# A change to a kernel

A Trainium2 kernel in raw Bass. Each change is traced through the code before it is run; then its result is given, and at the end why.

## The inputs

From the reference program:

~~~python
D_MODEL = 1024
BATCH = 1
SEQ = 1024
DEPTH = 2
DEC_BATCH = 8
DEC_SEQ = 4
PAST_LEN = 8192
PAGE_SIZE = 128
N_MIXERS = 2
BRANCH = D_MODEL
HEAD_DIM = 128
N_HEADS = BRANCH // HEAD_DIM
HEAD_DK = HEAD_DIM
HEAD_DV = HEAD_DIM
CONV_W = 3
HGRN_CHUNK = 64
N_CONV_LAYERS = (DEPTH + 1) // 2
N_HGRN_LAYERS = DEPTH // 2
RMS_EPS = 1e-6
LOG_F_FLOOR = -20.0
kernel_name = "hybrid_shortconv_hgrn2_decode_step"
_drawn_inputs = setup_inputs
def setup_inputs(seed: int = 0) -> dict:
    key = jax.random.key(seed)
    ks = jax.random.split(key, 11)
    E = BRANCH
    return {
        "x_prompt": jax.random.normal(ks[0], (BATCH, SEQ, D_MODEL), jnp.float32),
        "x_sample": jax.random.normal(ks[1], (DEC_BATCH, DEC_SEQ, D_MODEL), jnp.float32),
        "state_conv": jax.random.normal(ks[2], (N_CONV_LAYERS, DEC_BATCH, CONV_W - 1, E), jnp.float32),
        "state_hgrn": 0.5 * jax.random.normal(ks[3], (N_HGRN_LAYERS, DEC_BATCH, N_HEADS, HEAD_DK, HEAD_DV), jnp.float32),
        "norm_pre": 1.0 + 0.05 * jax.random.normal(ks[4], (DEPTH, D_MODEL), jnp.float32),
        "w_in": jax.random.normal(ks[5], (DEPTH, D_MODEL, 4 * E), jnp.float32) * D_MODEL ** -0.5,
        "conv_w": jax.random.normal(ks[6], (N_CONV_LAYERS, CONV_W, E), jnp.float32) * CONV_W ** -0.5,
        "hgrn_lb_logits": 0.5 * jax.random.normal(ks[7], (N_HGRN_LAYERS, E), jnp.float32),
        "hgrn_onorm": 1.0 + 0.05 * jax.random.normal(ks[8], (N_HGRN_LAYERS, HEAD_DV), jnp.float32),
        "w_out": jax.random.normal(ks[9], (DEPTH, E, D_MODEL), jnp.float32) * E ** -0.5,
        "norm_post": 1.0 + 0.05 * jax.random.normal(ks[10], (DEPTH, D_MODEL), jnp.float32),
    }
def setup_inputs(seed=0):
    import zlib
    import numpy as np
    out = dict(_drawn_inputs(seed))
    spreads = {}
    factors = {}
    for name, (base, spread) in spreads.items():
        noise = np.random.default_rng([zlib.crc32(name.encode()), seed]).standard_normal(out[name].shape)
        drawn = base * np.exp(spread * noise) if base else spread * noise
        out[name] = __import__('jax').numpy.asarray(drawn.astype(out[name].dtype))
    for name, factor in factors.items():
        out[name] = (out[name] * factor).astype(out[name].dtype)
    return out
~~~

## The kernel

This version passes the check below. Parts that the changes do not touch are left out, as marked.

~~~python
from contextlib import ExitStack
import concourse.bass as bass
from concourse import mybir
F32 = mybir.dt.float32
F32R = mybir.dt.float32r
U8 = mybir.dt.uint8
ALU = mybir.AluOpType
ACT = mybir.ActivationFunctionType
AX = mybir.AxisListType
P = 128
HP = P // 2
D = 1024
KT = D // P
NP = 1024
NB, NS = 8, 4
NSAMP = NB * NS
T = NP + NSAMP
CH = T // 3
NCH = 3
# ... lines 20 to 29 left out
HALF = D // 2
# ... lines 31 to 35 left out
PARTS = 4
class Events:
    def __init__(self, sem, names):
        self.sem, self.names = sem, list(names)
# ... lines 40 to 49 left out
    def at(self, round_, name):
        return round_ * len(self.names) + self.index[name] + 1
def build(nc, x_prompt, x_sample, state_conv, state_hgrn, norm_pre, w_in, conv_w, lb_logits, onorm,
          w_out, norm_post, y_prompt, y_sample, conv_p, conv_s, hgrn_p, hgrn_s):
    ctx = ExitStack()
    with ctx:
        def sb(name, shape, dt=F32):
            return ctx.enter_context(nc.sbuf_tensor(name, shape, dt))
        def sem(name):
            return ctx.enter_context(nc.semaphore(name))
        REG = 2 * KT * T
        SLOT = 2 * KH * HT
        reg_a = sb("reg_a", [P, REG], F32R)
        reg_b_at = nc.sbuf_base
        reg_b = sb("reg_b", [P, REG], F32R)
        ARENA = 11800
        arena_at = nc.sbuf_base
        arena = sb("arena", [P, ARENA])
        assert arena_at == reg_b_at + 4 * REG
        wsplit = sb("wsplit", [P, 2, 2, KT, P], F32R)
        wraw = sb("wraw", [P, 2, KT, P])
# ... lines 71 to 80 left out
        def wout_tile(reg, m):
            if m < 2:
                return [wsplit[:, m, i].rearrange("p k c -> p (k c)") for i in range(2)]
            at = 2 * (m - 2) * D
            return [reg[:, at + i * D:at + (i + 1) * D] for i in range(2)]
# ... lines 86 to 142 left out
        r_Q, r_f, r_q, r_kr, r_vr, r_g = [pl.take(T) for _ in range(6)]
# ... lines 144 to 148 left out
        r_tt = sb("r_tt", [P, T // 2])
# ... lines 150 to 158 left out
        r_o = r_kr
# ... lines 160 to 162 left out
        def rows_at(at):
            return arena[:, at:at + D]
        o_x = [rows_at(i * D) for i in range(3)]
        o_n = [rows_at((3 + i) * D) for i in range(2)]
        o_t = rows_at(5 * D + 224 + T)
        o_g = rows_at(8 * T + 64)
        o_tr = [rows_at(8 * T + 64 + (1 + i) * D) for i in range(2)]
        assert 8 * T + 64 + 3 * D <= ARENA
        y_smp = [rows_at(5 * D), o_tr[0]]
        STAGE_AT = (5 * D + 224 + T + D, 8 * T + 64 + 2 * D)
# ... lines 173 to 179 stand in the diff
        x_in = [sem(f"x_in{i}") for i in range(3)]
# ... lines 181 to 186 stand in the diff
                         + [f"b{g}{s}" for g in range(3) for s in "abc"]
                         + ["d0", "d1", "d2", "e0", "e1", "e2", "qb0", "as0"])
        S_AN = Events(sem("start_act_norm"), ["sq", "sd"])
        S_AT = Events(sem("start_act_split"), ["hi"])
        S_DN = Events(sem("start_dve_norm"), ["rs", "xn"])
        S_DT = Events(sem("start_dve_split"), ["ta", "tb"])
        S_LO = Events(sem("start_dve_lo"), ["lo"])
# ... lines 194 to 199 left out
        F_DVE = Events(sem("first_dve"), ["st", "cw", "a0", "a1", "a2", "last", "o"])
# ... lines 201 to 206 left out
        C_DVE = Events(sem("conv_dve"), [n.format("a") for n in PAIR] + ["u0", "u10", "u11", "st", "cw", "a0", "a1", "a2", "last"]
# ... lines 208 to 211 left out
        y_done, w_used, part_done, part_moved = sem("y_done"), sem("w_out_used"), sem("part_done"), sem("part_moved")
# ... lines 213 to 215 left out
        V_TR = Events(sem("turn_dve"), ["ga", "gb", "lo"])
        A_TR = Events(sem("turn_act"), ["hi"])
# ... lines 218 to 221 left out
        S_STG = Events(sem("sample_stage_act"), ["hi", "lo"])
# ... lines 223 to 225 left out
        PR = Events(sem("rec_pe"), ["vt", "dg", "kst", "L8", "L16", "us", "os", "L32", "L64",
                                    "kt", "u", "o0", "o1"])
        VR = Events(sem("rec_dve"), ["lb", "v3", "qc", "k", "fa", "f", "tt", "g4", "g3", "ri", "i3", "i2", "i1", "kq",
# ... lines 229 to 231 left out
        AR = Events(sem("rec_act"), ["gc", "vh", "vt", "kts", "os", "sqs", "kt", "sq0", "sq1", "sd"])
        pool_rec, pool_one, am_zero = sem("rec_pool"), sem("gate_ones"), sem("am_zero")
        E_ACT = Events(sem("last_head_act"), ["fa", "k", "qc"])
        ot_done, o_rdy, o_hi, o_lo = sem("ot_done"), sem("o_rdy"), sem("o_hi"), sem("o_lo")
# ... lines 236 to 241 left out
        NW2, NW3 = NW1 + KT, NW1 + 5 * KT
        LOADED = 2 * (KT - 1)
        G_IN2 = 4 * NQ
        G_OUT2 = G_IN2 + 4 * KT * NCH
# ... lines 246 to 250 left out
            return w[:, bass.ds(col, P)].rearrange("(k p) c -> p k c", p=P)
        def emptied(n):
            return n + 1
# ... lines 254 to 260 stand in the diff
        block = ctx.enter_context(nc.Block())
        @block.sync
        def _(sp):
            def load_w(n, src, slot, half, guard=True):
                if guard:
                    sp.wait_ge(w_lo, n - 1)
                sp.dma_start(wraw[:, slot], src).then_inc(w_in_s[slot], 16)
            def load_input(i):
                r = rows_of(i)
                src = x_prompt[0, i * P:(i + 1) * P, :] if i < 8 else x_sample.rearrange("b s d -> (b s) d")
                sp.dma_start(st_x[i % 3][0:r, :], src).then_inc(x_in[i % 3], 16)
            load_input(0)
            for src, row, n in ((norm_pre, PRE, 2), (norm_post, POST, 2), (conv_w[0], CW, 3), (lb_logits, LBL, 1)):
                sp.dma_start(st_vec[row:row + n * KT, :], src.rearrange("l (k p) -> (l k) p", p=P)).then_inc(vec_in, 16)
            sp.dma_start(st_vec[ONRM:ONRM + 1, :], onorm).then_inc(vec_in, 16)
            sp.dma_start(st_row[0:2 * NB, :], state_conv[0].rearrange("b w c -> (b w) c")).then_inc(cst_in, 16)
            for i in range(9):
                if i >= 3:
                    sp.wait_ge(S_DN.sem, S_DN.at(i - 3, "xn"))
                if i:
                    load_input(i)
                if i == 3:
                    load_w(0, wsrc(w_in[0], 0), 0, 0, False)
# ... lines 284 to 288 left out
            def load_pair(n, side, first=False):
                p = 2 * n + side
                for slot, t in ((0, 1 + 2 * side), (1, 2 * side)):
                    src = wsrc(w_in[0], n * P + (P + COL0[t]))
                    if first:
                        sp.wait_ge(w_lo, 3 + slot)
                    else:
                        sp.wait_ge(W_LO.sem, W_LO.at(p - 1, ("m4", "m3")[slot]))
                    sp.dma_start(wraw[:, slot], src).then_inc(w_in_s[slot], 16)
# ... lines 298 to 302 left out
            def wrows(w, k):
                return w[k * P:(k + 1) * P, :].rearrange("p (k c) -> p k c", k=KT)
# ... lines 305 to 307 left out
            def load_x(i):
                if i >= 3:
                    sp.wait_ge(V_PO.sem, V_PO.at(i - 3, "xn"))
                    sp.wait_ge(stored[i % 3], 16 * (i // 3))
                sp.dma_start(o_x[i % 3][0:rows_of(i), :], x_rows(i, False)).then_inc(xr_in[i % 3], 16)
            for k in range(KT):
                if k < 2:
                    sp.wait_ge(W_LO.sem, W_LO.at(LASTP, ("m4", "m3")[k]))
                load_w(NW1 + k, wrows(w_out[0], k), k % 2, None, k >= 2)
            sp.wait_ge(tail_act, 2)
            sp.dma_start(conv_p[0, 0], c_last18[0:2, :]).then_inc(cout, 16)
            sp.dma_start(conv_s[0].rearrange("b w c -> (b w) c"), c_last18[2:18, :]).then_inc(cout, 16)
            sp.wait_ge(oc_lo, KT)
            sp.wait_ge(cout, 32)
            sp.dma_start(o_g, norm_post[0:1, :].broadcast_to([P, D])).then_inc(g_in, 16)
            QC, FC, VC, ZC = 0, D, 2 * D, 3 * D
            for i in range(TT):
                if i == 0:
                    for first in range(3):
                        load_x(first)
                    load_w(NW2, wsrc(w_in[1], VC), 0, None)
                    load_w(NW2 + 1, wsrc(w_in[1], QC), 1, None)
                sp.wait_ge(V_PO.sem, V_PO.at(i, "x1"))
                sp.dma_start(x1_dram[i * P:i * P + rows_of(i), :], o_x[i % 3][0:rows_of(i), :]).then_inc(stored[i % 3], 16)
                if i + 3 < TT:
                    load_x(i + 3)
            load_w(NW2 + 2, wsrc(w_in[1], FC), 0, None)
            with sp.Fori(1, KT) as j:
# ... lines 336 to 343 stand in the diff
            sp.wait_ge(sp_out, KT * 16)
            sp.wait_ge(o_lo, KT)
            def load_x1(n):
                i = ORDER2[n]
                if n >= 3:
                    sp.wait_ge(stored[n % 3], 48 + 16 * (n // 3))
                sp.dma_start(o_x[n % 3][0:rows_of(i), :], x1_dram[i * P:i * P + rows_of(i), :]).then_inc(xr_in[n % 3], 16)
            load_x1(0)
            sp.dma_start(o_g, norm_post[1:2, :].broadcast_to([P, D])).then_inc(g_in, 16)
            load_x1(1)
            load_x1(2)
            for n in range(TT):
                i = ORDER2[n]
                if n == TT - 1:
                    sp.wait_ge(first_half_x, 1)
                    sp.dma_start(x_rows(i, True)[:, 0:HALF], o_x[n % 3][0:rows_of(i), 0:HALF]).then_inc(stored[n % 3], 16)
                    sp.wait_ge(V_P2.sem, V_P2.at(n, "x"))
                    sp.dma_start(x_rows(i, True)[:, HALF:], o_x[n % 3][0:rows_of(i), HALF:]).then_inc(stored[n % 3], 16)
                    continue
                sp.wait_ge(V_P2.sem, V_P2.at(n, "x"))
                sp.dma_start(x_rows(i, True), o_x[n % 3][0:rows_of(i), :]).then_inc(stored[n % 3], 16)
                if n + 3 < TT:
                    load_x1(n + 3)
            sp.wait_ge(cout, 32)
            for i in range(3):
                sp.wait_ge(stored[i], 96 + 16 * (i == (TT - 1) % 3))
        @block.gpsimd
        def _(pool):
# ... lines 372 to 407 left out
            def spread_v(h):
                pool.wait_ge(VR.sem, VR.at(h, "tt"))
                if h:
                    pool.wait_ge(ot_done, h)
                ones = arena[:, 0:2 * T].rearrange("p (g b n) -> p g b n", g=2, n=B8)[:, :, :, B4 - 1]
                pool.memset(ones, 1.0).then_inc(pool_one, 1)
                pool.wait_ge(VR.sem, VR.at(h, "kq"))
                pool.memset(r_am, 0.0).then_inc(am_zero, 1)
                pool.wait_ge(VR.sem, VR.at(h, "vs"))
                pool.tensor_tensor(kv_stk[0:STK, 0:NB * P].rearrange("p (b v) -> p b v", b=NB),
# ... lines 418 to 439 stand in the diff
            pe.wait_ge(vec_in, 5 * 16)
            nc.tensor.transpose(bank[7][:, 0:65], st_vec[0:65, :], ident[0:65, 0:65]).then_inc(K_PE, 1)
            pe.wait_ge(cst_in, 16)
            for k in range(KT):
                mm = nc.tensor.transpose(bank[6][:, k * 16:(k + 1) * 16], st_row[0:16, k * P:(k + 1) * P],
                                         ident[0:16, 0:16])
                if k < NQ:
                    mm.then_inc(bank_free[k], 1)
# ... lines 448 to 461 left out
            def group(b, w, src, c, use, mid=None):
                pe.wait_ge(bank_free[b], emptied(use))
# ... lines 464 to 470 left out
                mm.then_inc(proj_done, 1)
            def slot(i):
                return [wsplit[:, i, 0], wsplit[:, i, 1]]
            def first_group(g):
                t, q = (g % 2, g // 2) if g < 2 * NQ else (g // NQ, g % NQ)
                b = J0_BANK[g % 4]
                pe.wait_ge(bank_free[g % 4], emptied(g // 4))
                pe.wait_ge(w_lo, t + 1)
                pe.wait_ge(S_LO.sem, S_LO.at(q, "lo"))
# ... lines 480 to 486 left out
                mm.then_inc(proj_done, 1)
# ... lines 488 to 557 left out
            pe.wait_ge(C_DVE.sem, C_DVE.at(KT - 2, "last"))
# ... lines 559 to 566 left out
            def sample_products(k, halves_, w, src, layer, start, stop):
                own = slice(NP, T)
                pe.wait_ge(S_STG.sem, S_STG.at(layer, "lo"))
                for b, half in halves_:
# ... lines 571 to 574 left out
                    def low():
                        return nc.tensor.matmul(bank[b][0:NSAMP, :], src[0][:, k, own], w[1][:, cols],
                                                start=False, stop=stop, skip_group_check=True)
# ... lines 578 to 584 left out
            def products(k, halves_, w, src, i, start, stop):
                r = rows_of(i)
                if i == TT - 1:
                    return sample_products(k, halves_, w, src, 0 if src is o0 else 1, start, stop)
                for side, terms in ((0, (0, 1)), (1, (0,))):
                    for b, half in halves_:
                        for wi in terms:
                            mm = nc.tensor.matmul(bank[b][0:r, :], src[side][:, k, i * P:i * P + r],
                                                  w[wi][:, half * HALF:(half + 1) * HALF],
                                                  start=(start and side == 0 and wi == 0), stop=(stop and side == 1))
                return mm
# ... lines 596 to 639 left out
            h1, o1 = planes(reg_a), planes(reg_b)
            def tokens(c, n=P):
                return slice(c * P, c * P + n)
            def level(h, m):
# ... lines 644 to 649 left out
                else:
                    for i in range(2 * CK):
                        at, rows = i * HP, slice(i % 2 * HP, (i % 2 + 1) * HP)
# ... lines 653 to 661 left out
            def rec(h, s, last):
# ... lines 663 to 673 left out
                    nc.tensor.transpose(bank[7][0:STK, 128:256], r_vt[:, CK * P:CK * P + STK], ident[:, :]).then_inc(PR.now("vt"), 1)
                elif s == 3:
                    pe.wait_ge(VR.sem, VR.at(h, "vs"))
                    for i in range(2 * CK):
                        at, rows = i * HP, slice(i % 2 * HP, (i % 2 + 1) * HP)
# ... lines 679 to 686 left out
                elif s == 6:
# ... lines 688 to 692 left out
                    pe.wait_ge(AR.sem, AR.at(h, "vt"))
# ... lines 694 to 696 left out
                    mm.then_inc(PR.now("us"), 1)
# ... lines 698 to 706 left out
                    mm.then_inc(PR.now("os"), 1)
# ... lines 708 to 713 left out
                elif s == 8:
# ... lines 715 to 717 left out
                    mm.then_inc(PR.now("kt"), 1)
                elif s == 9:
                    pe.wait_ge(AR.sem, AR.at(h, "kt"))
# ... lines 721 to 723 left out
                    mm.then_inc(PR.now("u"), 1)
                elif s == 10:
                    pe.wait_ge(VR.sem, VR.at(h, f"s{CK - 1}"))
                    for c in range(CK):
# ... lines 728 to 731 left out
                        if c % 4 == 3:
                            mm.then_inc(PR.now(f"o{c // 4}"), 1)
            def tile(n, s, use):
                pe.wait_ge(w_lo, n + 1)
                for c in range(NCH):
                    yield lambda c=c, mid=None: group(c, slot(s), h1, c, use, mid)
            for n, (i, c) in enumerate(FIRST):
                pe.wait_ge(w_lo, NW2 + i + 1)
                if i == 0:
                    pe.wait_ge(V_TR.sem, V_TR.at((2, 5, 8)[c], "lo"))
# ... lines 742 to 745 left out
            def iteration(j, last):
                base = NW2 - 1 + 4 * j
                for t in range(4):
                    runs = list(tile(base + t, (1 + t) % 2, bank_use(base + t)))
                    for c in range(NCH):
                        runs[c](mid=(lambda: rec(j - 1, MID, last)) if 3 * t + c == 7 else None)
                        rec(j - 1, 3 * t + c, last)
# ... lines 753 to 790 stand in the diff
            for n, i in enumerate(ORDER2):
                b = 2 * (n % 4)
                where = ((b, 0), (b + 1, 1))
# ... lines 794 to 797 left out
                if n == TT - 1:
                    for half in range(2):
                        for k in range(KT):
                            mm = products(k, where[half:half + 1], wout_tile(reg_a, k), o1, i, k == 0, k == KT - 1)
                        mm.then_inc(y_done, 1)
                    continue
                if i >= PARTS:
                    for k in range(KT - 1):
                        products(k, where, wout_tile(reg_a, k), o1, i, k == 0, False)
                if n == 0:
                    pe.wait_ge(o_lo, KT)
                    pe.wait_ge(w_lo, NW3 + KT)
                products(KT - 1, where, wout_tile(reg_a, KT - 1), o1, i, i < PARTS, True).then_inc(y_done, 1)
        @block.scalar
        def _(act):
            A = nc.scalar.activation
            def split_hi(s, half, used, dst=None):
                act.wait_ge(w_in_s[s], (half + LOADED) * 16)
                act.wait_ge(proj_done, used)
                A(wsplit[:, s, 0] if dst is None else dst, wraw[:, s], ACT.Copy).then_inc(w_hi, 1)
            def normalise(i):
# ... lines 819 to 825 left out
                A(small[0:r, 16 + i:17 + i], small[0:r, i:i + 1], ACT.Sqrt, bias=eps[0:r, :],
                  scale=1.0 / D).then_inc(S_AN.now("sd"), 1)
            def first_hi(t):
                act.wait_ge(w_in_s[t % 2], 16 * (t // 2 + 1))
                if t >= 2:
                    act.wait_ge(proj_done, 2 * NQ - 1 + t % 2)
                A(wsplit[:, t % 2, 0], wraw[:, t % 2], ACT.Copy).then_inc(w_hi, 1)
            def token_hi(q):
# ... lines 834 to 837 left out
                ins.then_inc(S_AT.now("hi"), 1)
            us = c_u[:, UL:].rearrange("p (b s) -> p b s", b=NB)
            def first_v(q):
                act.wait_ge(proj_done, 2 * q + 1)
# ... lines 842 to 846 left out
                ins.then_inc(bank_free[b], 1)
# ... lines 848 to 1025 left out
                        act.wait_ge(VR.sem, VR.at(h, "qc"))
# ... lines 1027 to 1064 left out
            def rec(h, s, last):
# ... lines 1066 to 1075 left out
                elif s == 1:
                    if last is None:
                        act.wait_ge(V_TR.sem, V_TR.at(TT - 1, "lo"))
# ... lines 1079 to 1081 left out
                    act.wait_ge(PR.sem, PR.at(h, "vt"))
                    A(v_stk[0:STK, :], bank[7][0:STK, P:2 * P], ACT.Copy).then_inc(AR.now("vh"), 1)
                    for half in range(2):
                        ins = A(r_vt[:, half * 512:(half + 1) * 512], bank[5 + half][:, :], ACT.Copy)
                    ins.then_inc(AR.now("vt"), 1)
                    if last is not None:
                        turn_hi(last)
                elif s == 5:
                    act.wait_ge(PR.sem, PR.at(h, "kst"))
                    act.wait_ge(pool_rec, h + 1)
                    A(kv_stk[0:STK, CK * P:], bank[7][0:STK, 0:P], ACT.Copy).then_inc(AR.now("kts"), 1)
                elif s == 6:
                    act.wait_ge(PR.sem, PR.at(h, "os"))
                    A(r_os[:, :], bank[7][:, 0:P], ACT.Copy).then_inc(AR.now("os"), 1)
                    act.wait_ge(AR.sem, AR.at(h, "os"))
                    A(bank[7][:, P:2 * P], r_os[:, :], ACT.Square,
                      accum_out=small[:, CK:CK + 1]).then_inc(AR.now("sqs"), 1)
# ... lines 1099 to 1101 left out
                elif s == 8:
                    act.wait_ge(PR.sem, PR.at(h, "kt"))
                    for half in range(2):
                        ins = A(r_kt[:, half * 512:(half + 1) * 512], bank[5 + half][:, :], ACT.Copy)
                    ins.then_inc(AR.now("kt"), 1)
                elif s == 10:
                    act.wait_ge(PR.sem, PR.at(h, "o1"))
                    for half in range(2):
                        A(r_sq[:, half * 512:(half + 1) * 512], bank[3 + half][:, :], ACT.Square).then_inc(AR.now(f"sq{half}"), 1)
                    act.wait_ge(VR.sem, VR.at(h, "r1"))
                    A(small[:, 16:17 + CK], small[:, 0:CK + 1], ACT.Sqrt, bias=eps[:, :], scale=1.0 / P).then_inc(AR.now("sd"), 1)
# ... lines 1113 to 1115 left out
            for n, (i, c) in enumerate(FIRST):
                if n == 6:
                    for k in range(3):
                        act.wait_ge(stored[k], 48)
                    act.wait_ge(V_TR.sem, V_TR.at(TT - 1, "lo"))
                if n:
                    evac("vqf"[i], c, G_IN2 + n + 1, None)
                if n == 4:
                    split_hi(0, (NW2 + 2) // 2 + 1, G_IN2 + 5)
                if n == 5:
                    split_hi(1, (NW2 + 3) // 2 + 1, G_IN2 + 6)
            def iteration(j, last):
                for t, kind in enumerate("qzvf"):
                    for c in range(NCH):
                        if c == 0:
                            split_hi(t % 2, 2 * j + (NW2 + t) // 2 + 1, G_IN2 - 3 + 3 * t + 12 * j)
                        evac(kind, c, G_IN2 - 3 + 3 * t + c + 1 + 12 * j, j - 1)
                        rec(j - 1, 3 * t + c, last)
            iteration(1, None)
            with act.Fori(2, KT) as j:
                iteration(j, j - 2)
# ... lines 1137 to 1166 stand in the diff
                i = ORDER2[n]
                r = rows_of(i)
                if n >= 2:
                    act.wait_ge(V_P2.sem, V_P2.at(n - 2, "ms"))
# ... lines 1171 to 1174 left out
                for half in range(2):
                    act.wait_ge(y_done, TT + n + 1 + (half if n == TT - 1 else 0))
                    if i < PARTS:
                        act.wait_ge(V_Y.sem, V_Y.at(i, f"y{half}"))
                    if i == TT - 1:
                        act.wait_ge(S_SUM.sem, S_SUM.at(1, f"y{half}"))
                        src = y_smp[1][:, half * HALF:(half + 1) * HALF]
                    else:
                        src = o_part(i, half) if i < PARTS else bank[2 * (n % 4) + half]
                    square(src[0:r, :], o_n[n % 2][:, half * HALF:(half + 1) * HALF], A_P2,
# ... lines 1185 to 1193 left out
        def _(dve):
            V = nc.vector
            def split_lo(count, s, dst=None, hi=None):
                dve.wait_ge(w_hi, count)
                d, h = (wsplit[:, s, 1], wsplit[:, s, 0]) if dst is None else (dst, hi)
                V.tensor_tensor(d, wraw[:, s], h.bitcast(F32), ALU.subtract).then_inc(w_lo, 1)
# ... lines 1200 to 1205 left out
            V.tensor_tensor(st_lb[:, 0], cst[:, LBL:LBL + KT], cst[:, LBL:LBL + KT], ALU.subtract).then_inc(K_DVE, 1)
# ... lines 1207 to 1215 left out
            def token_lo(q):
                dve.wait_ge(S_AT.sem, S_AT.at(q, "hi"))
# ... lines 1218 to 1310 left out
            def block_lo(p, *names):
                for name in names:
                    dve.wait_ge(W_HI.sem, W_HI.at(p, name))
                    hi, lo = w_block(name)
# ... lines 1315 to 1362 left out
            def conv_o_lo(k):
                dve.wait_ge(oc_hi, k + 1)
                hi, lo = planes(reg_a)
                V.tensor_tensor(lo[:, k], o_raw[:, k * T:(k + 1) * T], hi[:, k].bitcast(F32), ALU.subtract).then_inc(oc_lo, 1)
            def out_lo(k):
                hi, lo = [w.rearrange("p (k c) -> p k c", k=KT) for w in wout_tile(reg_b, k)]
                split_lo(NW1 + k + 1, k % 2, lo, hi)
# ... lines 1370 to 1455 left out
            def scaled_y(n, r, V_ev, A_ev, sources, x_ready, split=False):
                for half in range(2):
# ... lines 1458 to 1460 left out
                    part = slice(half * HALF, (half + 1) * HALF)
# ... lines 1462 to 1470 left out
                part = slice(HALF if split else 0, D)
# ... lines 1472 to 1477 left out
                    dve.wait_ge(A_TR.sem, A_TR.at(i - 2, "hi"))
                    dve.wait_ge(V_TR.sem, V_TR.at(i - 2, "lo"))
# ... lines 1480 to 1488 left out
                dve.wait_ge(A_TR.sem, A_TR.at(i, "hi"))
# ... lines 1490 to 1521 left out
            def level(h, m):
                dve.wait_ge(VR.sem, VR.at(h, f"u{m // 2}"))
                dve.wait_ge(PR.sem, PR.at(h, f"L{m}"))
# ... lines 1525 to 1537 left out
                elif m >= 32:
                    for i in range(64 // m):
                        rows, cols = slice(2 * i * m, (2 * i + 1) * m), slice((2 * i + 1) * m, (2 * i + 2) * m)
# ... lines 1541 to 1553 left out
            def prepare(h, final=False):
                V.tensor_copy(lbh[:, :].unsqueeze(2), lb[:, :, bass.ds(h, 1)]).then_inc(VR.now("lb"), 1)
                for c in range(NCH):
                    dve.wait_ge(bank_free[c], emptied(bank_use(NW2) + 3 + 4 * h))
                V.tensor_copy(r_vt[:, CK * P:CK * P + STK].rearrange("p (g t) -> p g t", g=3),
                              r_vr[:, NP:].unsqueeze(1).broadcast_to([P, 3, NSAMP])).then_inc(VR.now("v3"), 1)
                if final:
                    dve.wait_ge(E_ACT.sem, E_ACT.at(0, "fa"))
                else:
                    V.tensor_copy(r_Q, r_q).then_inc(VR.now("qc"), 1)
                    dve.wait_ge(VR.sem, VR.at(h, "lb"))
                    V.tensor_scalar(r_K, r_kr, lbh[:, 1:2], None, ALU.mult).then_inc(VR.now("k"), 1)
                    V.tensor_scalar(r_f, r_f, lbh[:, 1:2], lbh[:, 0:1], ALU.mult, ALU.add).then_inc(VR.now("fa"), 1)
                    dve.wait_ge(VR.sem, VR.at(h, "fa"))
                V.tensor_scalar(r_f, r_f, F_FLOOR, None, ALU.max).then_inc(*VR.many(*(("qc", "k", "fa", "f") if final else ("f",))))
                dve.wait_ge(VR.sem, VR.at(h, "f"))
                V.tensor_tensor(r_tt[:, :], every(r_f, 2, 0), every(r_f, 2, 1), ALU.mult).then_inc(VR.now("tt"), 1)
            def gate(h):
                dve.wait_ge(ot_done, h + 1)
                for a, b, src in ((0, 512, bank[5][:, :]), (512, NP, bank[6][:, :])):
                    V.scalar_tensor_tensor(r_o[:, a:b], src, cst[:, ONRM:ONRM + 1], r_g[:, a:b], ALU.mult, ALU.mult)
                grouped = bank[7][:, 256:256 + P].rearrange("p (g n) -> p g n", g=NG)[:, :, 0:GR]
                V.scalar_tensor_tensor(r_o[:, NP:].rearrange("p (g n) -> p g n", g=NG), grouped, cst[:, ONRM:ONRM + 1],
                                       r_g[:, NP:].rearrange("p (g n) -> p g n", g=NG), ALU.mult, ALU.mult).then_inc(o_rdy, 1)
            def turn_lo(h):
# ... lines 1579 to 1591 stand in the diff
                    V.tensor_tensor(gq[7], t2, t3, ALU.mult).then_inc(VR.now("g4"), 1)
                    V.tensor_tensor(gk[0], f1, t1, ALU.mult)
                    V.tensor_tensor(gq[6], f6, t2, ALU.mult).then_inc(VR.now("g3"), 1)
                    dve.wait_ge(VR.sem, VR.at(h, "g3"))
# ... lines 1596 to 1602 left out
                    V.tensor_tensor(gq[2], gq[1], f2, ALU.mult).then_inc(VR.now("i2"), 1)
                    dve.wait_ge(VR.sem, VR.at(h, "i2"))
                    V.tensor_tensor(gk[4], gk[5], f5, ALU.mult).then_inc(VR.now("i1"), 1)
                elif s == 1:
# ... lines 1607 to 1612 stand in the diff
                    third = slice(2 * NSAMP, 3 * NSAMP)
                    V.tensor_tensor(v_stk[third, :], bank[7][third, P:2 * P], v_stk[third, :].bitcast(F32),
                                    ALU.subtract).then_inc(VR.now("vl"), 1)
                    V.tensor_copy(r_vt[0:NSAMP, CK * P:], bank[7][0:NSAMP, P:2 * P]).then_inc(VR.now("vs"), 1)
                    if last is not None and not final:
                        turn_lo(last)
                elif s == 3:
                    dve.wait_ge(PR.sem, PR.at(h, "dg"))
# ... lines 1621 to 1647 left out
                elif 5 <= s <= 6:
                    if s == 5:
                        dve.wait_ge(AR.sem, AR.at(h, "kts"))
                        second = slice(NSAMP, 2 * NSAMP)
                        V.tensor_tensor(kv_stk[second, CK * P:], bank[7][second, 0:P],
                                        kv_stk[second, CK * P:].bitcast(F32), ALU.subtract).then_inc(VR.now("kl"), 1)
# ... lines 1654 to 1659 stand in the diff
                    tot = r_tt[:, NP // 2:].rearrange("p (b two) -> p b two", two=2)[:, :, 0]
                    V.tensor_tensor(st, st, tot.unsqueeze(2).broadcast_to([P, NB, P]), ALU.mult).then_inc(VR.now("ss"), 1)
                    dve.wait_ge(VR.sem, VR.at(h, "ss"))
# ... lines 1663 to 1666 left out
                elif s == 9:
                    dve.wait_ge(PR.sem, PR.at(h, "u"))
# ... lines 1669 to 1679 left out
                elif s == 10:
                    for half in range(2):
                        dve.wait_ge(AR.sem, AR.at(h, f"sq{half}"))
                        V.tensor_reduce(small[:, 4 * half:4 * half + 4], r_sq[:, half * 512:(half + 1) * 512]
                                        .rearrange("p (c v) -> p c v", c=4), AX.X, ALU.add).then_inc(VR.now(f"r{half}"), 1)
                    dve.wait_ge(AR.sem, AR.at(h, "sd"))
# ... lines 1686 to 1694 left out
            def evac(kind, c, j):
                sig, buf = (q_sig, r_q) if kind == "q" else (z_sig, r_g)
                cols = slice(c * CH, (c + 1) * CH)
                dve.wait_ge(sig, 3 * j + (c + 1))
                V.scalar_tensor_tensor(buf[:, cols], buf[:, cols], QSCALE if kind == "q" else 1.0, bank[c][:, 0:CH],
                                       ALU.mult, ALU.mult).then_inc(bank_free[c], 1)
# ... lines 1701 to 1707 left out
            def iteration(j, last):
                prepare(j - 1)
                for t, kind in enumerate("qzvf"):
                    for c in range(NCH):
# ... lines 1712 to 1715 left out
                        rec(j - 1, 3 * t + c, last)
                        if c == 0:
                            split_lo(4 * j + (NW2 + t + 1), t % 2)
            iteration(1, None)
# ... lines 1720 to 1728 stand in the diff
            for n, i in enumerate(ORDER2):
                r = rows_of(i)
                if n:
# ... lines 1732 to 1735 left out
                if i < PARTS:
                    dve.wait_ge(y_done, TT + n + 1)
                    dve.wait_ge(part_moved, 2 * i + 2)
                    for half in range(2):
                        V.tensor_tensor(o_part(i, half), o_part(i, half), sources[half][:, :],
                                        ALU.add).then_inc(V_Y.now(f"y{half}"), 1)
                    sources = [o_part(i, half) for half in range(2)]
                scaled_y(n, r, V_P2, A_P2, sources, 48 + 16 * (n // 3 + 1), n == TT - 1).then_inc(V_P2.now("x"), 1)
_INS = ["x_prompt", "x_sample", "state_conv", "state_hgrn", "norm_pre", "w_in", "conv_w", "hgrn_lb_logits",
        "hgrn_onorm", "w_out", "norm_post"]
_OUTS = [(1, NP, D), (NB, NS, D), (1, 1, 2, D), (1, NB, 2, D), (1, 1, KT, P, P), (1, NB, KT, P, P)]
# ... lines 1747 to 1761 left out
~~~

## The check

Each version is built for the chip and then run in the instruction-level simulator with its race detector on. The run must end, and the outputs must be finite and agree with the reference within bounds. A version can fail by a data race, a semaphore race, a deadlock, NaN or inf, wrong values, a read of memory that it has not written, or a refusal by the build. The simulator fills memory that was never written with NaN and refuses most reads of bytes that still belong to an earlier tile. The race detector takes semaphore waits and drains, with what follows from them, as order. Queue order serves between TensorE's matmuls and transposes, except in the row-tile case below; on another engine it does not order a compute instruction's write after an earlier compute instruction's read, whatever the distance. It also counts as data races, when nothing orders them, two engines on one PSUM bank and 32-partition quadrant, reads included; two matmuls from different row tiles of one tiling mode into one bank and quadrant; and two Pool instructions in which different Q7 cores both read or both write the same 16 partitions, the cores being counted from each operand's start partition. A wait on an engine's compute instruction covers its earlier compute instructions. Most reads of SBUF or PSUM bytes last written under another tensor's name are refused, padding included.

## Change 1, to the kernel above

~~~diff
--- before.py
+++ after.py
@@ -173,7 +173,7 @@
         stage = [nc.alloc_sbuf_tensor_at(f"sample_stage{i}", [P, 2 * KT * NSAMP], F32R, offset=arena_at + 4 * at)
                  for i, at in enumerate(STAGE_AT)]
         def o_part(i, half):
-            rows = (r_q, r_vr, wraw[:, 0].rearrange("p k c -> p (k c)"), wraw[:, 1].rearrange("p k c -> p (k c)"))[i]
+            rows = (wraw[:, 0].rearrange("p k c -> p (k c)"), wraw[:, 1].rearrange("p k c -> p (k c)"), r_q, r_vr)[i]
             return rows[:, half * HALF:(half + 1) * HALF]
         bank = [ctx.enter_context(nc.psum_tensor(f"bank{i}", [P, 512], F32)) for i in range(8)]
         x1_dram = nc.dram_tensor("x1_scratch", (T, D), F32, kind="Internal").ap()
@@ -181,6 +181,7 @@
         vec_in, cst_in = sem("vec_in"), sem("cst_in")
         w_in_s = [sem(f"w_loaded{i}") for i in range(2)]
         w_hi, w_lo = sem("w_hi"), sem("w_lo")
+        out_in_q, out_in_v, out_in_f = sem("w_out_in_q"), sem("w_out_in_v"), sem("w_out_in_f")
         proj_done = sem("proj_done")
         bank_free = [sem(f"bank_free{i}") for i in range(4)]
         pool_ev = Events(sem("pool_ev"), ["id0", "id"] + [f"m{m}{s}" for m in MASKED for s in "abc"]
@@ -254,7 +255,11 @@
         def bank_use(n):
             return n - KT
         MID = 6.5
-        SPLIT_OUT = {3: (1, 2), 4: (3,), 5: (4,), 6: (5,), 7: (6,), 8: (7,)}
+        OUT_RAW = (wraw[:, 0], wraw[:, 1], *[r[:, 0:D].rearrange("p (k c) -> p k c", k=KT) for r in (r_q, r_vr, r_f)],
+                   wraw[:, 0], wraw[:, 1], r_q[:, 0:D].rearrange("p (k c) -> p k c", k=KT))
+        SLOT0, SLOT1 = (NW3 // 2 + 1 + LOADED) * 16, ((NW3 + 1) // 2 + 1 + LOADED) * 16
+        OUT_LANDED = ((w_in_s[0], SLOT0), (w_in_s[1], SLOT1), (out_in_q, 16), (out_in_v, 16), (out_in_f, 16),
+                      (w_in_s[0], SLOT0 + 16), (w_in_s[1], SLOT1 + 16), (out_in_q, 32))
         def rows_of(i):
             return P if i < CK else NSAMP
         FIRST = ((0, 0), (0, 1), (1, 0), (1, 1), (0, 2), (1, 2), (2, 0), (2, 1), (2, 2))
@@ -336,8 +341,23 @@
                 for t, col in enumerate((QC, ZC - P, VC, FC)):
                     load_w(NW2 - 1 + t + j * 4, wsrc(w_in[1], j * P + col), (1 + t) % 2, None)
             load_w(NW3 - 1, wsrc(w_in[1], ZC + (KT - 1) * P), 1, None)
-            for k in range(KT):
-                load_w(NW3 + k, wrows(w_out[1], k), k % 2, None)
+            def load_out(k):
+                sp.dma_start(OUT_RAW[k], wrows(w_out[1], k)).then_inc(OUT_LANDED[k][0], 16)
+            for k in range(2):
+                sp.wait_ge(w_lo, NW3 - 1 + k)
+                load_out(k)
+            sp.wait_ge(E_ACT.sem, E_ACT.at(0, "qc"))
+            load_out(2)
+            sp.wait_ge(w_lo, NW3 + 1)
+            load_out(5)
+            sp.wait_ge(PR.sem, PR.at(KT - 1, "vt"))
+            load_out(3)
+            sp.wait_ge(VR.sem, VR.at(KT - 1, "i1"))
+            sp.wait_ge(AR.sem, AR.at(KT - 1, "gc"))
+            load_out(4)
+            for k in (6, 7):
+                sp.wait_ge(w_lo, NW3 + k - 4)
+                load_out(k)
             for i in range(3):
                 sp.wait_ge(stored[i], 48)
             sp.wait_ge(s0_out, KT * 16)
@@ -418,22 +438,8 @@
                                    v_stk[0:STK, :].bitcast(F32).unsqueeze(1).broadcast_to([STK, NB, P]),
                                    bmask[0:STK, :].unsqueeze(2).broadcast_to([STK, NB, P]),
                                    ALU.mult).then_inc(pool_rec, 1)
-            def out_lo(k):
-                hi, lo = [w.rearrange("p (k c) -> p k c", k=KT) for w in wout_tile(reg_a, k)]
-                pool.wait_ge(w_lo, NW3 + k)
-                pool.wait_ge(w_hi, NW3 + k + 1)
-                pool.tensor_tensor(lo, wraw[:, k % 2], hi.bitcast(F32), ALU.subtract).then_inc(w_lo, 1)
-            for h in range(KT - 1):
+            for h in range(KT):
                 spread_v(h)
-            out_lo(0)
-            spread_v(KT - 1)
-            out_lo(1)
-            out_lo(2)
-            pool.wait_ge(o_hi, KT - 1)
-            at = (KT - 2) * 2 * T
-            pool.tensor_tensor(reg_b[:, at + T:at + 2 * T], r_o, reg_b[:, at:at + T].bitcast(F32), ALU.subtract).then_inc(o_lo, 1)
-            for k in range(3, KT):
-                out_lo(k)
         @block.tensor
         def _(pe):
             pe.wait_ge(pool_ev.sem, pool_ev.at(0, "id"))
@@ -753,38 +759,77 @@
             iteration(1, None)
             with pe.Fori(2, KT) as j:
                 iteration(j, j - 2)
-            def part(n, ks):
-                if ks[0] == 0:
-                    if n >= NCH:
-                        pe.wait_ge(part_moved, n - 2)
-                    else:
+            HH, LH, HL = (0, 0), (1, 0), (0, 1)
+            PART_BANK = (0, 1, 2, 3, 0, 1, 2, 0)
+            def terms(n, k, which):
+                i, half = n // 2, n % 2
+                for side, wi in which:
+                    mm = nc.tensor.matmul(bank[PART_BANK[n]][:, :], o1[side][:, k, i * P:(i + 1) * P],
+                                          wout_tile(reg_a, k)[wi][:, half * HALF:(half + 1) * HALF],
+                                          start=(k == 0 and (side, wi) == HH), stop=False, skip_group_check=True)
+                return mm
+            def high(k, which=(HH, LH)):
+                pe.wait_ge(w_hi, NW3 + k + 1)
+                if LH in which:
+                    pe.wait_ge(o_lo, k + 1)
+                else:
+                    pe.wait_ge(o_hi, k + 1)
+                for n in range(NCH):
+                    if k == 0:
                         pe.wait_ge(bank_free[n], emptied(bank_use(NW3)))
-                for k in ks:
-                    mm = products(k, ((n % 3, n % 2),), wout_tile(reg_a, k), o1, n // 2, k == 0, k == KT - 2)
-                if ks[-1] == KT - 2:
-                    mm.then_inc(part_done, 1)
-            def first_parts(*ks):
-                for k in ks:
-                    pe.wait_ge(w_lo, NW3 + k + 1)
+                    terms(n, k, which)
+            def low(k, which=(HL,)):
+                pe.wait_ge(w_lo, NW3 + k + 1)
+                if LH in which:
                     pe.wait_ge(o_lo, k + 1)
-                    for n in range(NCH):
-                        part(n, (k,))
-            others = tuple(range(KT - 1))
-            FILL = {3: (0, 1), 4: (2,), 5: (3,), 6: (4,), 7: (6,)}
-            FILL2 = {9: (3,), 10: (4, 5), 11: (6, 7)}
+                for n in range(NCH):
+                    mm = terms(n, k, which)
+                    if k == KT - 2:
+                        mm.then_inc(part_done, 1)
+            def part(n, moved):
+                pe.wait_ge(part_moved, moved)
+                for k in range(KT - 1):
+                    mm = terms(n, k, (HH, HL, LH))
+                mm.then_inc(part_done, 1)
             runs = list(tile(NW3 - 1, 1, bank_use(NW3 - 1)))
-            for s in range(12):
-                if s < 2:
-                    runs[s]()
-                if s == 7:
-                    rec(KT - 1, MID, KT - 2)
-                    first_parts(5)
-                rec(KT - 1, s, KT - 2)
-                if s == 1:
-                    runs[2]()
-                first_parts(*FILL.get(s, ()))
-                for n in FILL2.get(s, ()):
-                    part(n, others)
+            H = KT - 1
+            for s in range(2):
+                runs[s]()
+                rec(H, s, KT - 2)
+            runs[2]()
+            high(0)
+            low(0)
+            rec(H, 3, KT - 2)
+            for k in (1, 2):
+                high(k)
+                low(k)
+            high(3)
+            high(4)
+            rec(H, 5, KT - 2)
+            high(5)
+            rec(H, 6, KT - 2)
+            high(6, (HH,))
+            rec(H, MID, KT - 2)
+            low(3)
+            rec(H, 7, KT - 2)
+            pe.wait_ge(VR.sem, VR.at(H, "c32"))
+            for k in range(KT - 2):
+                terms(3, k, (HH, LH, HL) if k < 4 else (HH, LH))
+            terms(3, KT - 2, (HH,))
+            low(4)
+            low(5)
+            low(KT - 2, (LH, HL))
+            for k in (4, 5):
+                terms(3, k, (HL,))
+            terms(3, KT - 2, (LH, HL)).then_inc(part_done, 1)
+            part(4, 1)
+            rec(H, 8, KT - 2)
+            part(5, 2)
+            rec(H, 9, KT - 2)
+            part(6, 3)
+            pe.wait_ge(part_moved, 4)
+            rec(H, 10, KT - 2)
+            part(7, 5)
             pe.wait_ge(part_moved, 2 * PARTS - 1)
             turn_output(KT - 1)
             pe.wait_ge(part_moved, 2 * PARTS)
@@ -1137,30 +1182,38 @@
             def move_parts(first, last):
                 for n in range(first, last):
                     act.wait_ge(part_done, n + 1)
-                    A(o_part(n // 2, n % 2), bank[n % 3][:, :], ACT.Copy).then_inc(part_moved, 1)
+                    A(o_part(n // 2, n % 2), bank[(0, 1, 2, 3, 0, 1, 2, 0)[n]][:, :], ACT.Copy).then_inc(part_moved, 1)
             def split_out(k):
-                split_hi(k % 2, (NW3 + k) // 2 + 1, G_OUT2, wout_tile(reg_a, k)[0].rearrange("p (k c) -> p k c", k=KT))
+                act.wait_ge(*OUT_LANDED[k])
+                act.wait_ge(proj_done, G_OUT2 if k else G_OUT2 - 3)
+                A(wout_tile(reg_a, k)[0].rearrange("p (k c) -> p k c", k=KT), OUT_RAW[k], ACT.Copy).then_inc(w_hi, 1)
             act.wait_ge(VR.sem, VR.at(KT - 1, "lb"))
             for c in range(NCH):
                 act.wait_ge(bank_free[c], emptied(bank_use(NW2) + 3 + 4 * (KT - 1)))
             A(r_f, r_f, ACT.Identity, bias=lbh[:, 0:1], scale=lbh[:, 1:2]).then_inc(E_ACT.now("fa"), 1)
+            split_out(0)
             A(r_K, r_kr, ACT.Identity, scale=lbh[:, 1:2]).then_inc(E_ACT.now("k"), 1)
             A(r_Q, r_q, ACT.Copy).then_inc(E_ACT.now("qc"), 1)
-            split_hi(0, NW3 // 2 + 1, G_OUT2 - 3)
-            for s in range(12):
-                rec(KT - 1, s, KT - 2)
-                if s == 1:
-                    for c in range(NCH):
-                        act.wait_ge(proj_done, G_OUT2 - 3 + c + 1)
-                        A(r_g[:, c * CH:(c + 1) * CH], bank[c][:, 0:CH], ACT.Silu).then_inc(bank_free[c], 1)
-                if s == 8:
-                    move_parts(0, 3)
-                for k in SPLIT_OUT.get(s, ()):
-                    split_out(k)
-                if s == 10:
-                    move_parts(3, 4)
+            H = KT - 1
+            for s in range(2):
+                rec(H, s, KT - 2)
+            for c in range(NCH):
+                act.wait_ge(proj_done, G_OUT2 - 3 + c + 1)
+                A(r_g[:, c * CH:(c + 1) * CH], bank[c][:, 0:CH], ACT.Silu).then_inc(bank_free[c], 1)
+            for k in range(1, 7):
+                split_out(k)
+            rec(H, 5, KT - 2)
+            split_out(7)
+            rec(H, 6, KT - 2)
+            move_parts(0, 3)
+            rec(H, 7, KT - 2)
+            move_parts(3, 4)
             act.wait_ge(w_lo, NW3 + KT)
-            move_parts(4, 2 * PARTS)
+            move_parts(4, 5)
+            rec(H, 8, KT - 2)
+            move_parts(5, 7)
+            rec(H, 10, KT - 2)
+            move_parts(7, 8)
             turn_hi(KT - 1)
             act.wait_ge(o_lo, KT)
             def squares_2(n):
@@ -1579,13 +1632,17 @@
                 dve.wait_ge(o_hi, h + 1)
                 V.tensor_tensor(reg_b[:, bass.ds(h * 2 * T + T, T)], r_o, reg_b[:, bass.ds(h * 2 * T, T)].bitcast(F32),
                                 ALU.subtract).then_inc(o_lo, 1)
+            def out2_lo(k):
+                hi, lo = [w.rearrange("p (k c) -> p k c", k=KT) for w in wout_tile(reg_a, k)]
+                dve.wait_ge(w_hi, NW3 + k + 1)
+                V.tensor_tensor(lo, OUT_RAW[k], hi.bitcast(F32), ALU.subtract).then_inc(w_lo, 1)
             def rec(h, s, last, final=False):
                 f1, f2, f5, f6, f7 = [every(r_f, B8, i) for i in (1, 2, 5, 6, 7)]
                 t1, t2, t3 = [every(r_tt[:, :], B4, i) for i in (1, 2, 3)]
                 gk, gq = [[every(g, B8, i) for i in range(B8)] for g in (r_gk, r_gq)]
                 if s == 0:
                     if final:
-                        dve.wait_ge(E_ACT.sem, E_ACT.at(0, "qc"))
+                        dve.wait_ge(E_ACT.sem, E_ACT.at(0, "k"))
                     if last is not None:
                         gate(last)
                     dve.wait_ge(VR.sem, VR.at(h, "tt"))
@@ -1607,6 +1664,8 @@
                     dve.wait_ge(VR.sem, VR.at(h, "i1"))
                     dve.wait_ge(AR.sem, AR.at(h, "gc"))
                     dve.wait_ge(pool_one, h + 1)
+                    if final:
+                        dve.wait_ge(E_ACT.sem, E_ACT.at(0, "qc"))
                     V.tensor_tensor(r_kq, r_kq, arena[:, 0:2 * T], ALU.mult).then_inc(VR.now("kq"), 1)
                     dve.wait_ge(PR.sem, PR.at(h, "vt"))
                     dve.wait_ge(AR.sem, AR.at(h, "vh"))
@@ -1654,6 +1713,10 @@
                     level(h, 1 << (s - 2))
                 elif s == 7:
                     level(h, 32)
+                    if final:
+                        turn_lo(last)
+                        for k in (4, 5, 6):
+                            out2_lo(k)
                     dve.wait_ge(PR.sem, PR.at(h, "us"))
                     dve.wait_ge(VR.sem, VR.at(h, "u2"))
                     st = r_s.rearrange("p (b v) -> p b v", b=NB)
@@ -1720,9 +1783,12 @@
             with dve.Fori(2, KT) as j:
                 iteration(j, j - 2)
             prepare(KT - 1, True)
+            out2_lo(0)
+            OUT_AFTER = {1: (1, 2), 6: (3,), 7: (7,)}
             for s in range(12):
                 rec(KT - 1, s, KT - 2, True)
-            dve.wait_ge(o_lo, KT - 1)
+                for k in OUT_AFTER.get(s, ()):
+                    out2_lo(k)
             gate(KT - 1)
             turn_lo(KT - 1)
             dve.wait_ge(g_in, 32)
~~~

### Trace

1. Hunks in order.
 - `o_part`: wraw slots become tiles 0 and 1; r_q and r_vr become tiles 2 and 3.
 - Three new semaphores: `out_in_q`, `out_in_v`, `out_in_f`.
 - `OUT_RAW` and `OUT_LANDED` give staging buffers and landing counts for the eight w_out[1] row blocks.
 - SP: `load_out` in order 0, 1, 2, 5, 3, 4, 6, 7 with new guards.
 - Pool: `out_lo` and one o_lo subtraction go.
 - PE: `terms`, `high`, `low`, a new `part`, bank 3 for part 3, rec steps 2, 4 and 11 not called.
 - ACT: new `split_out`, moved `move_parts`, fewer rec calls.
 - DVE: `out2_lo`, `turn_lo(last)` at s=7, the `qc` wait moved to before kq, the end wait on o_lo removed.

2. Landing counts. The old split of block k waited `((NW3+k)//2+1+LOADED)*16`. Blocks 0 and 1 keep those values as SLOT0 and SLOT1. Block 5 is the next load into slot 0 (+16) and block 6 the next into slot 1 (+16). r_q takes block 2 (16) and block 7 (32). The Trainium skill's DMA page says two in-flight DMAs on one semaphore can fill each other's count. Block 5 waits w_lo NW3+1, block 6 NW3+2, block 7 NW3+3; each value needs a low split whose high split already saw the previous landing. The counts cannot mix.

3. w_lo order. The last looped split is j=7, t=3: 28+NW2+4 = NW2+32 = NW3. DVE then runs out2_lo 0; 1, 2 after s=1; 3 after s=6; 4, 5, 6 inside s=7; 7 after s=7. w_lo climbs NW3+1 to NW3+8 in index order from one engine. ACT splits 0, then 1 to 6, then 7, also in order.

4. Is each raw buffer free when loaded?
 - Block 0 waits NW3-1 and block 1 NW3, the old guards.
 - r_q (block 2) waits E_ACT `qc`, the copy r_q to r_Q, which follows the bank_free waits covering DVE's evacuations.
 - r_vr[:, 0:D] (block 3) waits PR `vt` of head 7; DVE's v3 copy touches only columns from NP.
 - r_f (block 4) waits VR `i1`, after the f1 to f7 products, and AR `gc`. `tot` reads r_tt. Any later r_f reader would be in left-out lines; none is printed.

5. Is the split destination free? Block 0 writes wsplit slot 0, read by tile NW3-2, finished at proj_done G_OUT2-3. The others wait G_OUT2, so tile NW3-1 and all reads of h1 in reg_a are over. Block 7 ends at column 12D = 12288, below REG = 16896. DVE's low parts wait w_hi and inherit this.

6. Does moving part 0 onto wraw[:, 0] overwrite block 5? part_done first rises in `low(6)`, after PE waits w_lo NW3+7, so blocks 5 and 6 are already subtracted. Parts 4 to 7 go to r_q and r_vr after ACT's `w_lo, NW3 + KT`; block 7 in r_q is finished. ACT's own earlier reads are covered by the same chains.

7. Accumulation. HH, LH and HL are all needed. For parts 0 to 2, k=0 to 5 get all three and k=6 gets HH then LH, HL. Part 3: k=0 to 3 all; k=4, 5 HH, LH then HL; k=6 HH then LH, HL. Parts 4 to 7 take all. Only k=0 HH has start=True, once per bank use, and it is issued first. stop is always False; the Trainium skill's PSUM page says last_mm has no observable effect, and the calls pass skip_group_check=True.

8. Banks. PART_BANK is 0,1,2,3,0,1,2,0. Part 4 waits moved 1, part 5 waits 2, part 6 waits 3, part 7 waits 5, since part 4 held bank 0. Bank 3 is taken after VR `c32` and given to the outputs of rec 10 after moved 4. The banks of L64 and `u` are in left-out lines; the printed guards imply that neither is bank 3.

9. Could the engines wait in a circle?
 - DVE out2_lo(1) needs ACT's silu, thus PE runs[2], which follows PE rec 1; DVE's s=1 needs only vt and vh. Free.
 - ACT split 6, before rec 5, needs load 6, thus w_lo NW3+2 from DVE after s=1. Loads 3 and 4 ahead of it in SP need vt, i1 and gc, all early.
 - PE `high(6, (HH,))` needs o_hi 7, from ACT's turn_hi(6) in rec 1. `low(3)` needs DVE after s=6, whose L16 precedes it.
 - DVE s=7 needs L32 from PE rec MID, then w_hi NW3+7, already given. PE `low(6)` then gets o_lo 7 and w_lo NW3+7.
 - ACT's parts 0 to 2 wait on that; nothing in DVE's printed s=7 waits on the moves. Block 7 was split before rec 6.
 - ACT rec 8 needs PE rec 8 after part 4, moved 1 satisfied. ACT moves 5 and 6 need PE rec 9, which needs AR `kt`, given in rec 8. Free.

10. Skipped rec calls. In PE, `elif s == 3` directly follows the vt block, so no s=2 body exists. In ACT, s=5 follows s=1 and s=10 follows s=8. PE's s=4 body, if any, would be in left-out lines; the chain ends at s=10.

11. Removed `dve.wait_ge(o_lo, KT - 1)`. turn_lo(6) now reads r_o on DVE, and gate(7) later writes r_o on DVE. Queue order does not order that pair under the check. Between them s=7 issues `ss` and executes `dve.wait_ge(VR.sem, VR.at(h, "ss"))`; `ss` is issued after turn_lo(6), so its completion covers that read. Closed.

12. The relaxed wait at s=0: gate(6) writes r_o = r_kr, last read by ACT `k`, still waited. r_Q enters at kq, after the new qc wait. For VR, `many` still posts qc, k, fa and f together. Pool's spread_v(7) keeps its waits, and all o_lo and w_lo increments are now DVE's, in count order.

13. Weighing. No printed line leaves a fault. The riskiest new accesses are the early DMAs into r_f and r_vr, closed by i1/gc and vt, and part 3 in bank 3, closed by c32 and moved 4. The remaining exposure is hidden aliases, hidden bank choices and the never-stopped groups. The forecast is that the run ends with matching outputs.

Verdict before the run: it passes the check (chance of passing: 77 in 100).

### Result

The version passed the check. It also gave the right result on a Trainium2 chip.

## Why change 1 passed

A near version failed with a data race:

~~~text
RaceCondition: Single-core race (core 0)
WRITE(arena) without proper synchronization with prior op READ(arena) which is Activation instruction #601, but this WRITE is only synchronized with Activation instructions through #600.
Prior Instruction I-5212 : ACT Activation out=[dt.float32@arena_set+2176:[[11800, 128], [1, 1056]]] in=[dt.float32@arena_set+6400:[[11800, 128], [1, 1056]], 0, dt.float32@lbh_set+1:[[2, 128], [1, 1]], 0] func=ActivationFunctionType.Identity  update:S[last_head_act]++1
[cut]
~~~

From that version to this one:

~~~diff
--- before.py
+++ after.py
@@ -1642,4 +1642,6 @@
                 gk, gq = [[every(g, B8, i) for i in range(B8)] for g in (r_gk, r_gq)]
                 if s == 0:
+                    if final:
+                        dve.wait_ge(E_ACT.sem, E_ACT.at(0, "k"))
                     if last is not None:
                         gate(last)
~~~

The easiest place to break is the final head's `gate(last)`. It writes `r_o`, and the code has `r_o = r_kr`. ACT computes `r_K` from `r_kr` beside DVE, as before, but now after `split_out(0)`. Before writing, DVE waits `E_ACT.at(0, "k")`. The names run `["fa", "k", "qc"]`, so that is count 2, and the `r_kr` read is complete. The `qc` wait, relaxed at s=0, returns before `r_kq`, where `r_Q` is needed.

The near version lacks exactly the `k` wait. Its message names the prior read as ACT #601: Identity, an in-operand of `arena_set+6400` with 1056 columns, scale from `lbh`, and an update of `last_head_act`. Its input and output differ and its bias is 0, so it is the `k` activation, not the in-place `fa`. DVE was synchronized only through #600, likely `split_out(0)`, whose `w_hi` increment `out2_lo(0)` waits for. The message as cut does not print the writer; likely it is `gate(KT - 2)`.

The deciding rule comes from the message and the stated check: a write must be ordered after another engine's earlier read by a wait that covers that read, and a wait on #600 does not cover #601. Other new reuses are guarded too: `i1` and `gc` before the DMA into `r_f`, `vt` before the DMA into `r_vr`, and `ss` between `turn_lo(6)` and `gate(7)`.

The trace in hindsight. Step 12 decided it: it names `r_o = r_kr`, last read by ACT `k`, "still waited", which is the pair that the near run breaks. Step 13 ranked other accesses as riskier.

Step 9 has false statements. "DVE's s=1 needs only vt and vh": the printed lines also wait for `i1`, `gc`, `pool_one` and `qc`; none depends on the late work, so no circle arises. "ACT moves 5 and 6 need PE rec 9": move 5 needs `part(5, 2)`, issued after rec 8 and before rec 9; only move 6 follows rec 9.

Step 8 guessed the banks of `L64` and `u`, step 4 left later `r_f` readers open, and step 10 a possible s=4 body. The simulator pass settles those for the checker, and the chip run separately gave right results.

To carry over. When a wait on another engine's event is relaxed to an earlier one, list each buffer the following instructions overwrite, aliases such as `r_o = r_kr` included, and check that the remaining wait covers that buffer's last reader, not merely the instruction before it.
